# A change to a kernel

A Trainium2 kernel in raw Bass. Each change is traced through the code before it is run; then its result is given, and at the end why.

## The inputs

From the reference program:

~~~python
D_MODEL = 2048
BATCH = 1
SEQ = 256
DEPTH = 1
GDN_HEAD_DIM = 128
GDN_HEADS = D_MODEL // GDN_HEAD_DIM
GDN_WIDTH = GDN_HEADS * GDN_HEAD_DIM
CONV_K = 4
CHUNK = 64
SWA_HEAD_DIM = 64
SWA_Q_HEADS = D_MODEL // SWA_HEAD_DIM
SWA_KV_HEADS = SWA_Q_HEADS // 8
SWA_Q_WIDTH = SWA_Q_HEADS * SWA_HEAD_DIM
SWA_KV_WIDTH = SWA_KV_HEADS * SWA_HEAD_DIM
WINDOW = 128
N_BRANCH = 2
D_FF = 4 * D_MODEL
PROJ_SIZES = (3 * GDN_WIDTH, GDN_WIDTH, GDN_HEADS, GDN_HEADS, SWA_Q_WIDTH, SWA_KV_WIDTH, SWA_KV_WIDTH, N_BRANCH * D_MODEL)
D_IN = 3 * GDN_WIDTH + GDN_WIDTH + 2 * GDN_HEADS + SWA_Q_WIDTH + 2 * SWA_KV_WIDTH + N_BRANCH * D_MODEL
NORM_EPS = 1e-6
kernel_name = "hybrid_gdn_swa_gated_parallel_trunk"
_drawn_inputs = setup_inputs
def setup_inputs(seed: int = 0) -> dict:
    key = jax.random.key(seed)
    ks = jax.random.split(key, 16)
    f32 = jnp.float32
    nrm = lambda k, shape, scale: jax.random.normal(k, shape, f32) * scale
    dt = jnp.exp(jax.random.uniform(ks[5], (DEPTH, GDN_HEADS), f32, np.log(1e-3), np.log(1e-1)))
    return {
        "x": jax.random.normal(ks[0], (BATCH, SEQ, D_MODEL), f32),
        "norm1_g": 1.0 + nrm(ks[1], (DEPTH, D_MODEL), 0.02),
        "w_in": nrm(ks[2], (DEPTH, D_MODEL, D_IN), D_MODEL ** -0.5),
        "conv_w": nrm(ks[3], (DEPTH, CONV_K, 3 * GDN_WIDTH), CONV_K ** -0.5),
        "a_log": jnp.log(jax.random.uniform(ks[4], (DEPTH, GDN_HEADS), f32, 1.0, 16.0)),
        "dt_bias": dt + jnp.log(-jnp.expm1(-dt)),
        "gdn_norm_g": 1.0 + nrm(ks[6], (DEPTH, GDN_HEAD_DIM), 0.02),
        "attn_sinks": nrm(ks[7], (DEPTH, SWA_Q_HEADS), 0.5),
        "w_branch_gdn": nrm(ks[8], (DEPTH, GDN_WIDTH, D_MODEL), GDN_WIDTH ** -0.5),
        "w_branch_swa": nrm(ks[9], (DEPTH, SWA_Q_WIDTH, D_MODEL), SWA_Q_WIDTH ** -0.5),
        "w_out": nrm(ks[10], (DEPTH, D_MODEL, D_MODEL), D_MODEL ** -0.5),
        "norm2_g": 1.0 + nrm(ks[11], (DEPTH, D_MODEL), 0.02),
        "w_ff_up": nrm(ks[12], (DEPTH, D_MODEL, D_FF), D_MODEL ** -0.5),
        "w_ff_down": nrm(ks[13], (DEPTH, D_FF, D_MODEL), D_FF ** -0.5),
        "final_norm_g": 1.0 + nrm(ks[14], (D_MODEL,), 0.02),
    }
def setup_inputs(seed=0):
    import zlib
    import numpy as np
    out = dict(_drawn_inputs(seed))
    spreads = {}
    factors = {'norm1_g': 4.347,
     'gdn_norm_g': 8.0,
     'attn_sinks': 142.203,
     'norm2_g': 12.745,
     'final_norm_g': 21.416}
    for name, (base, spread) in spreads.items():
        noise = np.random.default_rng([zlib.crc32(name.encode()), seed]).standard_normal(out[name].shape)
        drawn = base * np.exp(spread * noise) if base else spread * noise
        out[name] = jnp.asarray(drawn.astype(out[name].dtype))
    for name, factor in factors.items():
        out[name] = (out[name] * factor).astype(out[name].dtype)
    return out
~~~

## The kernel

This version passes the check below. Parts that the changes do not touch are left out, as marked.

~~~python
from contextlib import ExitStack
import concourse.bass as bass
from concourse import mybir
import numpy as np
ALU = mybir.AluOpType
ACT = mybir.ActivationFunctionType
F32 = mybir.dt.float32
F32R = mybir.dt.float32r
U32 = mybir.dt.uint32
AX_X = mybir.AxisListType.X
P = 128
T = 256
NT = T // P
D = 2048
KT = D // P
DFF = 4 * D
NB = 512
HG = 4
NG = 4
C = 64
NCH = T // C
U = NT * HG
HQ = 8
CK = 2
CPO = KT // CK
RING = 4
AHEAD = 3
EPS = 1e-6
NEG = -3.0e38
LEVELS = 5
OUT_SWA = 4 * NG
OUT_MIX1 = OUT_SWA + 5
OUT_MIX2 = OUT_MIX1 + 8
OUT_WO = OUT_MIX2 + 8
OUT_FF = OUT_WO + 4
# ... lines 36 to 65 left out
SP_K, SP_Q, SP_V, SP_O, SP_DIST = (0, 3), (5, 7), (14, 16), (36, 38), 4
STEPS, HALVES = 64, 128
PAIRS, QUADS = HQ // 2, HQ // 4
SWA_MIXED, SWA_TURN = (2, 18), (13, 29)
Q = 32
UP_T, UP_HI, UP_LO = range(0, 8), 10, 13
# ... lines 72 to 77 stand in the diff
            return where.enter_context(nc.sbuf_tensor(name, shape, dt))
        def sem(name):
            return ctx.enter_context(nc.semaphore(name))
        masks = sb("masks_sb", [P, 4 * P + 16 * C])
# ... lines 82 to 86 left out
        raw = sb("raw", [P, RING, CK * NB])
        w_hi = sb("w_hi", [P, RING, CK * NB], F32R)
        w_lo = sb("w_lo", [P, RING, CK * NB], F32R)
# ... lines 90 to 93 left out
        vs = sb("vs", [P, NT, 4 * C])
        with ExitStack() as first:
            wba = sb("wba", [P, 2 * NB], F32R, first)
        with ExitStack() as mixers:
            og_hi = sb("og_hi", [P, KT, T], F32R, mixers)
            og_lo = sb("og_lo", [P, KT, T], F32R, mixers)
            with ExitStack() as gdn:
# ... lines 101 to 107 left out
                mats = sb("mats", [P, 7, U, C], where=gdn)
                solve = sb("solve", [P, U, 2, C], where=gdn)
                S = sb("S", [P, HG, P], where=gdn)
                scall = sb("scall", [P, 9 * 32], where=gdn)
                scg = sb("scg", [P, 9 * U], where=gdn)
                cwg = sb("cwg", [P, 3, HG, 4], where=gdn)
                rg = sb("rg", [P, 5, 8], where=gdn)
            with ExitStack() as swa:
                os_hi = sb("os_hi", [P, KT, T], F32R, swa)
                os_lo = sb("os_lo", [P, KT, T], F32R, swa)
                gb = sb("gb", [P, NT, NB], where=swa)
                qTs = sb("qTs", [P, 4, T], where=swa)
# ... lines 120 to 126 stand in the diff
                esink = sb("esink", [P, HQ, 2], where=swa)
        with ExitStack() as mlp:
            act_hi = sb("act_hi", [P, 32, T], F32R, mlp)
            act_lo = sb("act_lo", [P, 32, T], F32R, mlp)
            rbuf = sb("rbuf", [P, 2, NT, NB], where=mlp)
            nat = sb("nat", [P, NT, D], where=mlp)
            fgain = sb("fgain_sb", [P, D], where=mlp)
        acc = ctx.enter_context(nc.psum_tensor("acc", [P, 2, NT, NB], F32))
        J = ctx.enter_context(nc.psum_tensor("J", [P, 4, NB], F32))
        ident, tri, chunk_ones, ones = (masks[:, i * P:(i + 1) * P] for i in range(4))
        (tri64, eye64, upi, up, nlow1, nup1, *levels) = (
            masks[:, 4 * P + i * C:4 * P + (i + 1) * C] for i in range(16))
        up_level, low_level = levels[:LEVELS], levels[LEVELS:]
        fronts = [a[:, 12:16].rearrange("p a t -> p (a t)").bitcast(F32) for a in (og_hi, og_lo)]
        bounce = [nc.dram_tensor(f"bounce{i}", (P, NT * NB), F32, kind="Internal").ap() for i in range(2)]
# ... lines 142 to 147 stand in the diff
        conv_w = colp[:, 0:192].rearrange("p (k n c) -> p k n c", k=3, c=4)
        gain_cols = (colp[:, 192:192 + KT], None, colp[:, 192 + KT:192 + 2 * KT])
        gdn_gain = colp[:, 224:225]
        chunk_sel = colp[:, 225:227]
# ... lines 152 to 229 left out
        ident_in, colp_in = sem("ident_in"), sem("colp_in")
        first_in = [sem(f"first_in{c}") for c in range(2)]
        first_hi, first_lo, first_turn = (sem(n) for n in ("first_hi", "first_lo", "first_turn"))
        params_in, x_in, x_back, raw_in = sem("params_in"), [sem(f"x_in{i}") for i in range(5)], [sem(f"x_back{i}") for i in range(4)], [sem(f"raw_in{i}") for i in range(RING)]
        hi_ready, lo_ready, chunk_used = sem("hi_ready"), sem("lo_ready"), sem("chunk_used")
        ssq_x, sum_link, sum_ready, half_ready, r_x = (
            sem(n) for n in ("ssq_x", "sum_link", "sum_ready", "half_ready", "r_x"))
        turn_T, turn_hi, turn_lo = sem("turn_T"), sem("turn_hi"), sem("turn_lo")
        wba_ready, ba_done, baT_ready, ba_T, ba_link, ba_act = (
            sem(n) for n in ("wba_ready", "ba_done", "baT_ready", "ba_T", "ba_link", "ba_act"))
        g_ready, decay_done, sc_ready = sem("g_ready"), sem("decay_done"), sem("sc_ready")
        rawg_done, cw_ready, par_ready = sem("rawg_done"), sem("cw_ready"), sem("par_ready")
        front_out, front_in, front_T = sem("front_out"), sem("front_in"), sem("front_T")
        k_T32, k_out, k_in, q_T32, q_out, q_in = (sem(n) for n in ("k_T32", "k_out", "k_in", "q_T32", "q_out", "q_in"))
        v_T32, v_out, v_in, o_T32, o_out, o_in = (sem(n) for n in ("v_T32", "v_out", "v_in", "o_T32", "o_out", "o_in"))
        conv_0, conv_tap, tanh_done, silu_done = (
            sem(n) for n in ("conv_0", "conv_tap", "tanh_done", "silu_done"))
        vb_done, nsq_done, nssq_done, nr_link, nr_done, norm_done = (
            sem(n) for n in ("vb_done", "nsq_done", "nssq_done", "nr_link", "nr_done", "norm_done"))
        inv_link, beta_done, beta_rows = sem("inv_link"), sem("beta_done"), sem("beta_rows")
        nq_done = sem("nq_done")
        rows_rhs, rows_done, arg_done, exp_done, mask_done = (
            sem(n) for n in ("rows_rhs", "rows_done", "arg_done", "exp_done", "mask_done"))
        kk_done, kqp_done, kqm_done, at_ready, x0_link, xu_link, u0_ready, bt_ready, vpass, w_ready, zpass, inv_done, solve_set = (
            sem(n) for n in ("kk_done", "kqp_done", "kqm_done", "at_ready", "x0_link", "xu_link", "u0_ready", "bt_ready", "vpass", "w_ready", "zpass", "inv_done", "solve_set"))
        qt_done, qt_copied = sem("qt_done"), sem("qt_copied")
        s_ready, p1_done, rh_done, p2_done, vo_done, vq_done, o_done, p3_done = (
            sem(n) for n in ("s_ready", "p1_done", "rh_done", "p2_done", "vo_done", "vq_done", "o_done", "p3_done"))
        osq_done, ossq_done, or_done, on_done, og_hi_done, og_lo_done = (
            sem(n) for n in ("osq_done", "ossq_done", "or_done", "on_done", "og_hi_done", "og_lo_done"))
        kv_a, kv_d, kv_T, kT_done, sq_a, sq_d = (sem(n) for n in ("kv_a", "kv_d", "kv_T", "kT_done", "sq_a", "sq_d"))
# ... lines 261 to 266 stand in the diff
        relu_done, relu_sq, up_T, act_hi_done, act_lo_done = (
            sem(n) for n in ("relu_done", "relu_sq", "up_T", "act_hi_done", "act_lo_done"))
        x_added, y_dve, y_act, y_out = sem("x_added"), sem("y_dve"), sem("y_act"), sem("y_out")
        half_used, half_added, nat_ready, nat_link = (sem(n) for n in ("half_used", "half_added", "nat_ready", "nat_link"))
        block = ctx.enter_context(nc.Block())
        @block.sync
        def _(sp):
            def x_part(n):
                cols = X_COLS[n]
                sp.dma_start(xres[:, :, cols], x[:, :, cols]).then_inc(x_in[n], 16)
            for c in range(2):
                x_part(c)
                sp.dma_start(raw[:, c, 0:NB], weights[c][:, 0:NB]).then_inc(first_in[c], 16)
                sp.dma_start(raw[:, c, NB:], weights[c][:, NB:]).then_inc(raw_in[c], 16)
            for c in range(2, RING):
                x_part(c)
                sp.dma_start(raw[:, c], weights[c]).then_inc(raw_in[c], 16)
            x_part(RING)
            def front_write(k):
                w, n = divmod(k, 3)
                sp.wait_ge(rawg_done, 4 * w + n + 1)
                if k > 1:
                    sp.wait_ge(front_T, k - 1)
                sp.dma_start(bounce[k % 2], slot(n)).then_inc(front_out, 16)
            def front_read(k):
                sp.wait_ge(front_out, 16 * (k + 1))
                if k:
                    sp.wait_ge(front_T, k)
                if k > 2 and k % 3 == ITEM_Q:
                    sp.wait_ge(vb_done, k // 3)
# ... lines 297 to 301 left out
            def quarters(dst, kept, done):
                for to in range(P // Q):
                    sp.dma_start(dst[to * Q:(to + 1) * Q].rearrange("i (r f) -> i r f", r=P // Q),
                                 kept.rearrange("(r i) (p f) -> i p r f", i=Q, p=P // Q)[:, to]).then_inc(done, 16)
            def turn_back(c, g):
                if c == SP_K[0]:
                    sp.wait_ge(k_T32, g + 1)
                    sp.dma_start(k_bounce, slot(ITEM_K)).then_inc(k_out, 16)
                if c == SP_K[1]:
                    sp.wait_ge(k_out, 16 * (g + 1))
                    quarters(k_rows, k_bounce, k_in)
                if c == SP_Q[0]:
                    sp.wait_ge(q_T32, g + 1)
                    sp.dma_start(q_bounce, slot(ITEM_Q)).then_inc(q_out, 16)
                if c == SP_Q[1]:
                    sp.wait_ge(q_out, 16 * (g + 1))
                    if g:
                        sp.wait_ge(nsq_done, 2 * g)
                    quarters(q_rows, q_bounce, q_in)
                if c == SP_V[0]:
                    sp.wait_ge(v_T32, g + 1)
                    sp.dma_start(v_bounce, slot(ITEM_V)).then_inc(v_out, 16)
                if c == SP_V[1]:
                    sp.wait_ge(v_out, 16 * (g + 1))
                    quarters(v_rows, v_bounce, v_in)
                if c == SP_O[0]:
                    sp.wait_ge(o_T32, g + 1)
                    sp.dma_start(o_bounce, o_turning).then_inc(o_out, 16)
                if c == SP_O[1]:
                    sp.wait_ge(o_out, 16 * (g + 1))
                    if g < NG - 1:
                        sp.wait_ge(silu_done, 4 * g + 6)
                    quarters(o_rows(g), o_bounce, o_in)
            def groups(a, b):
                for c in range(a, b):
                    for g in range(NG):
                        turn_back(c - 4 * CPO * (g + 1), g)
                    for n in range(3):
                        for w in range(NG):
                            if c == 4 * CPO * w + SP_OUT[n]:
                                front_write(3 * w + n)
                            if c == 4 * CPO * w + SP_BACK[n]:
                                front_read(3 * w + n)
                    sp.wait_ge(lo_ready, c - RING + 1)
                    sp.dma_start(raw[:, c % RING], weights[c]).then_inc(raw_in[c % RING], 16)
            def stream(a, b):
                with sp.Fori(a, b) as q:
                    for i in range(RING):
                        sp.wait_ge(lo_ready, RING * q + (i - RING + 1))
                        sp.dma_start(raw[:, i], weights[bass.ds(RING * q + i, 1)].rearrange(
                            "a p n -> p (a n)")).then_inc(raw_in[i], 16)
            first_swa = OUT_MIX1 * CPO // RING
# ... lines 354 to 360 stand in the diff
                for n, w in enumerate(Y_DVE):
                    sp.wait_ge(y_dve, len(Y_DVE) * t + n + 1)
                    sp.dma_start(out[:, t, w], nat[:, t, w]).then_inc(y_out, 16)
            sp.wait_ge(y_out, 16 * (len(Y_DVE) + len(Y_ACT)) * NT)
        @block.tensor
        def _(pe):
            mm, tr = nc.tensor.matmul, nc.tensor.transpose
            def product(par, t, aT_hi, aT_lo, c, k, first, last):
                kt = c * CK + k
                w, tok, o = slice(k * NB, (k + 1) * NB), slice(t * P, (t + 1) * P), acc[:, par, t]
                mm(o, aT_hi[:, kt, tok], w_hi[:, c % RING, w], start=first, stop=False)
                mm(o, aT_hi[:, kt, tok], w_lo[:, c % RING, w], start=False, stop=False)
                return mm(o, aT_lo[:, kt, tok], w_hi[:, c % RING, w], start=False, stop=last)
            def by_halves(c0, par, aT_hi, aT_lo, nch):
                for t in range(NT):
                    for c in range(nch - RING, nch):
                        if t == 0:
                            pe.wait_ge(lo_ready, c0 + (c + 1))
# ... lines 379 to 381 left out
            def opening():
# ... lines 383 to 394 left out
                for c in range(2):
# ... lines 396 to 409 left out
                    pe.wait_ge(lo_ready, c + 1)
# ... lines 411 to 413 left out
            def output(c0, par, aT_hi, aT_lo, free, jobs=None, nch=CPO, h0=0, before=None, end=None, fine=None, begin=0):
                for c in range(begin, nch if end is None else end):
                    if before:
                        before(c)
                    pe.wait_ge(lo_ready, c0 + (c + 1))
# ... lines 419 to 467 left out
            def gdn_step(s, g):
                if s == PE_ROWS:
# ... lines 470 to 472 left out
                    mm(J[:, 2], chunk_ones, mat(M_B0), start=True, stop=True).then_inc(rows_done, 1)
# ... lines 474 to 496 left out
                for c in range(NCH):
# ... lines 498 to 521 left out
                    if s == PE_P3[c]:
# ... lines 523 to 525 left out
                        for m in range(2):
                            for par in range(2):
                                r = rows(par)
                                ins = mm(s_new(2 * m + par), kn3[r, 2 * c + m], VO[r, m * P:(m + 1) * P], start=True, stop=True)
                        ins.then_inc(p3_done, 1)
            def turn_q(j):
                pe.wait_ge(sq_a, j + 1)
                pe.wait_ge(sq_d, j + 1)
                for m in range(HG):
                    for t in range(NT):
                        ins = tr(J[:, m, (2 + t) * P:(3 + t) * P],
                                 xres[:, t, j * NB + m * P:j * NB + (m + 1) * P], ident)
# ... lines 538 to 551 stand in the diff
                for a in range(2):
                    for pb in range(2):
                        r = slice(pb * C, pb * C + C)
                        mm(J[:, 2 * a + pb, 0:P], qTs[r, 2 * q + a, 0:P], kT[r, j, 0:P], start=True, stop=True)
                        ins = mm(J[:, 2 * a + pb, P:3 * P], qTs[r, 2 * q + a, P:T], kT[r, j], start=True, stop=True)
                ins.then_inc(score_done, 1)
            def turn_probs():
                for a in range(2):
                    for t in range(NT):
                        for pb in range(2):
                            ins = tr(J[:, 2 * t + a, pb * P:(pb + 1) * P], prob[:, 2 * a + pb, t * P:(t + 1) * P], ident)
                ins.then_inc(p_T, 1)
            def swa_step(h, j):
                if j == 0 and h == 0:
                    turn_q(0)
                for q in range(QUADS):
                    n = QUADS * j + q
# ... lines 569 to 583 stand in the diff
                    pe.wait_ge(wba_ready, 2)
                    for kt in range(KT):
                        w = slice(kt * 64, (kt + 1) * 64)
                        o = J[0:64, 1, 0:T]
                        mm(o, wba[:, w], hT_hi[:, kt, :], start=(kt == 0), stop=False)
                        ins = mm(o, wba[:, w], hT_lo[:, kt, :], start=False, stop=(kt == KT - 1))
                    ins.then_inc(ba_done, 1)
                if h == 21:
                    pe.wait_ge(baT_ready, 1)
                    for t in range(NT):
                        for i in range(2):
                            ins = mm(J[:, 0, t * 32:(t + 1) * 32], baT[:, t * P:(t + 1) * P], eye64[0:64, i * 32:(i + 1) * 32],
# ... lines 596 to 642 left out
            for n in range(5):
                output((OUT_SWA + n) * CPO, n % 2, hT_hi, hT_lo, free5[n], kv_step, h0=16 * n,
# ... lines 645 to 650 left out
            def mix1(j):
                c0 = j * (2 * CPO) + OUT_MIX1 * CPO
                output(c0, 1, hT_hi, hT_lo, [(gate_done, j)], lambda h: swa_step(h, j), h0=0)
                output(c0 + CPO, 0, og_hi, og_lo, [(sq_a, 4), (sq_d, 4), (merged, j)], lambda h: swa_step(h, j), h0=16)
            for j in range(4):
# ... lines 656 to 662 stand in the diff
                       None if j else last_values)
                output(c0 + CPO, 0, os_hi, os_lo, [(merged, j + 4), (os_lo_done, 4 * QUADS)])
            for i in range(4):
                free = [(gate_done, 8)] if i == 0 else [(merged, 8)] if i == 1 else [(x_added, i - 1)]
                output((OUT_WO + i) * CPO, 1 - i % 2, og_hi, og_lo, free,
# ... lines 668 to 691 left out
        def _(act):
            A = nc.scalar.activation
            def split(q, k):
# ... lines 695 to 697 left out
                act.wait_ge(raw_in[slot], 16 * (q + (dq + 1)))
                if not isinstance(q, int) or RING * q + k > RING - 1:
                    act.wait_ge(chunk_used, RING * q + (k - RING + 1))
                A(w_hi[:, slot], raw[:, slot], ACT.Copy).then_inc(hi_ready, 1)
# ... lines 702 to 745 left out
            def norm_squares(g):
                act.wait_ge(k_in, 16 * (P // Q) * (g + 1))
# ... lines 748 to 752 left out
            def q_squares(g):
                act.wait_ge(q_in, 16 * (P // Q) * (g + 1))
# ... lines 755 to 757 left out
            def gdn_step(h, g):
# ... lines 759 to 790 left out
                if h == ACT_VB:
                    act.wait_ge(v_in, 16 * (P // Q) * (g + 1))
# ... lines 793 to 820 left out
                for c in range(NCH):
                    if h == ACT_VO[c]:
                        act.wait_ge(p2_done, NCH * g + (c + 1))
                        A(VO[:, 0:2 * P], J[:, 1, 0:2 * P], ACT.Copy).then_inc(vo_done, 1)
                        if c == 0:
                            A(vU[:, 0:2 * P], J[:, 3, 0:2 * P], ACT.Copy).then_inc(o_done, 1)
                        else:
                            A(VO[:, 2 * P:4 * P], J[:, 3, 0:2 * P], ACT.Copy).then_inc(vq_done, 1)
# ... lines 829 to 835 left out
            def og_step(h, g):
                if g >= 0 and h == OG_AT[g]:
                    act.wait_ge(o_in, 16 * (P // Q) * (g + 1))
                    for b in range(2):
                        for par in range(2):
                            ins = A(og_head(og_hi, g, 2 * b + par), o_turned(g, b, par), ACT.Copy, scale=gdn_gain)
                        ins.then_inc(og_hi_done, 1)
            def take_q(j):
                act.wait_ge(q_T, j + 1)
                A(qTs[:, 0:2].rearrange("p a (t q) -> p a t q", t=NT), spare(0).rearrange("p a (t q) -> p a t q", t=NT),
# ... lines 846 to 854 stand in the diff
                    take_q(0)
                for i in range(PAIRS):
                    n, a = divmod(PAIRS * j + i, 2)
# ... lines 858 to 864 stand in the diff
                            A(prob[:, w, P:2 * P], sbuf_s[:, w, P:2 * P], ACT.Exp, bias=negm[:, s, 1:2],
                              accum_out=lsum[:, s, 1:2])
                            ins = A(esink[:, s], negm[:, s], ACT.Exp, bias=sinks[:, j * HQ + s:j * HQ + s + 1])
# ... lines 868 to 882 stand in the diff
            act.wait_ge(half_ready, 1)
            A(part[:, 0, 0:1], stat[:, 4:5], ACT.Copy)
            def first_split(c, k, landed, done):
                w = slice(k * NB, (k + 1) * NB)
                act.wait_ge(landed, 16)
                A(w_hi[:, c, w], raw[:, c, w], ACT.Copy).then_inc(done, 1)
# ... lines 889 to 891 left out
            first_split(0, 1, raw_in[0], hi_ready)
            first_split(1, 0, first_in[1], first_hi)
            first_split(1, 1, raw_in[1], hi_ready)
# ... lines 895 to 899 left out
            def decay_step(h):
# ... lines 901 to 907 left out
                if h == 17:
                    act.wait_ge(params_in, 64)
                    A(wba_hi, w_ba_sb, ACT.Copy).then_inc(wba_ready, 1)
# ... lines 911 to 929 left out
            def read(q_end, ops):
                def f():
                    act.wait_ge(chunk_used, RING * q_end)
                    ops()
                return f
            def window(q0, jobs):
                for n in range(4):
                    def ops(n=n):
                        if q0 == 0 and n == 0:
                            act.wait_ge(r_x, 3)
                        if q0:
                            act.wait_ge((k_out, q_out, v_out, silu_done)[n], (4 if n == ITEM_Z else 16) * (q0 // CPO))
# ... lines 942 to 954 left out
                    output(q0 + n * (CPO // RING), jobs, read(q0 + (n + 1) * (CPO // RING), ops), h0=16 * n,
                           turned=0 if q0 == 0 and n == 0 else None)
# ... lines 957 to 977 left out
            for n in range(5):
                def ops(n=n):
                    if n == 0:
# ... lines 981 to 984 left out
                        A(vs[:, 0], acc[:, 0, 0, T:2 * T], ACT.Copy, scale=row_scale(0, 0)).then_inc(kv_a, 1)
# ... lines 986 to 999 left out
            def mix1(j):
                q = j * 4 + OUT_MIX1 * 2
                output(q, lambda h: swa_step(h, j), read(q + 2, gate(1, j)), h0=0)
                output(q + 2, lambda h: swa_step(h, j), lambda: None, h0=16)
            for j in range(4):
# ... lines 1005 to 1011 stand in the diff
                output(q + 2, None, lambda: None)
            def add_squares(n, first, dst):
                def job(h):
                    if h == 4 and n:
# ... lines 1016 to 1030 left out
            def up_job(p, kt, cnt):
                def job(h):
                    if h == UP_HI:
                        act.wait_ge(up_T, cnt)
                        A(act_hi[:, bass.ds(kt, 4), :], turned_up(p).rearrange("p (a t) -> p a t", a=4), ACT.Copy).then_inc(act_hi_done, 1)
# ... lines 1036 to 1053 left out
            for t in range(NT):
# ... lines 1055 to 1060 left out
                for i, w in enumerate(Y_ACT):
                    if i:
                        act.wait_ge(nat_link, 2 * t + 1)
                    A(nat[:, t, w], nat[:, t, w], ACT.Copy, scale=row_scale(2, t)).then_inc(y_act, 1)
# ... lines 1065 to 1067 left out
        def _(dve):
            V = nc.vector
            tt, ts, stt = V.tensor_tensor, V.tensor_scalar, V.scalar_tensor_tensor
            def split(q, k):
# ... lines 1072 to 1074 left out
                dve.wait_ge(hi_ready, RING * q + (k + 1))
                tt(w_lo[:, slot], raw[:, slot], w_hi[:, slot].bitcast(F32), ALU.subtract).then_inc(lo_ready, 1)
# ... lines 1077 to 1085 left out
            def turn(k, i):
                hi, lo = (og_hi, og_lo) if k == 1 else (hT_hi, hT_lo)
# ... lines 1088 to 1123 left out
            def take_front(n, g):
                k = 3 * g + n
                dve.wait_ge(front_in, 16 * 8 * (k + 1))
                V.transpose(front(n).rearrange("p m (b j) -> p b m j", j=Q),
                            fronts[n % 2].rearrange("p (b m i) -> p b m i", m=HG, i=Q)).then_inc(front_T, 1)
            def back_turn(a, n, done):
                V.transpose(slot(n).rearrange("p (r u i) -> p r u i", r=P // Q, u=U),
                            a.rearrange("p (u r j) -> p r u j", r=P // Q, u=U)).then_inc(done, 1)
            def gdn_step(h, g):
                if h == DVE_CW:
                    V.tensor_copy(cwg[:], conv_w[:, :, bass.ds(g * HG, HG), :]).then_inc(cw_ready, 1)
# ... lines 1135 to 1170 left out
                if h == DVE_ROWS:
                    dve.wait_ge(rows_done, g + 1)
                    tt(mat(M_V), J[:, 2].rearrange("p (u c) -> p u c", u=U), wide(scu(DCOL), C), ALU.subtract).then_inc(x0_link, 1)
# ... lines 1174 to 1176 left out
                if h == DVE_NK:
# ... lines 1178 to 1180 left out
                    V.reciprocal(rg[:, 4], rg[:, 0]).then_inc(inv_link, 1)
# ... lines 1182 to 1220 left out
                for c in range(NCH):
# ... lines 1222 to 1237 left out
                    if h == DVE_S[c]:
                        dve.wait_ge(p3_done, 3 * g + (c + 1))
                        if c == 0:
                            V.tensor_copy(S[:, 0::2], J[:, 2, 0:2 * P].rearrange("p (m e) -> p m e", m=2))
                            V.tensor_copy(S[:, 1::2], J[:, 1, 2 * P:4 * P].rearrange("p (m e) -> p m e", m=2)).then_inc(s_ready, 1)
# ... lines 1243 to 1258 left out
                if h == DVE_OT:
                    dve.wait_ge(on_done, g + 1)
                    V.transpose(o_turning.rearrange("p (q u j) -> p q u j", q=P // Q, u=U),
                                vU.rearrange("p (u q i) -> p q u i", q=P // Q, u=U)).then_inc(o_T32, 1)
            def og_step(h, g):
                if g >= 0 and h == OG_AT[g]:
                    for b in range(2):
                        dve.wait_ge(og_hi_done, 2 * g + (b + 1))
                        for par in range(2):
                            hi, lo = (og_head(o, g, 2 * b + par) for o in (og_hi, og_lo))
                            for a in range(2):
                                ins = stt(out=lo[:, :, a], in0=o_turned(g, b, par)[:, :, a], scalar=gdn_gain,
                                          in1=hi[:, :, a].bitcast(F32), op0=ALU.mult, op1=ALU.subtract)
                        ins.then_inc(og_lo_done, 1)
            def take_q(j):
                dve.wait_ge(q_T, j + 1)
# ... lines 1275 to 1285 stand in the diff
                for i in range(PAIRS):
                    pair, a = slice(2 * i, 2 * i + 2), i % 2
                    two = slice(2 * a, 2 * a + 2)
                    if h == BIAS[i]:
                        dve.wait_ge(score_done, QUADS * j + i // 2 + 1)
                        if i == 0:
                            dve.wait_ge(dist_in, 16)
                        if PAIRS * j + i > 1:
                            dve.wait_ge(exps_done, PAIRS * j + i - 1)
                        for pb in range(2):
                            ins = stt(out=sbuf_s[:, 2 * a + pb], in0=dist[:, 0:3 * P],
                                      scalar=slopes[:, j * HQ + 2 * i + pb:j * HQ + 2 * i + pb + 1],
                                      in1=J[:, 2 * a + pb, 0:3 * P], op0=ALU.mult, op1=ALU.add)
                        ins.then_inc(bias_done, 1)
                        dve.wait_ge(bias_done, PAIRS * j + (i + 1))
                        tt(sbuf_s[:, two, P:2 * P], sbuf_s[:, two, P:2 * P], sbuf_s[:, two, 2 * P:3 * P], ALU.max).then_inc(pick_link, 1)
                        dve.wait_ge(pick_link, PAIRS * j + (i + 1))
                        V.tensor_reduce(rmax[:, pair], sbuf_s[:, two, 0:2 * P].rearrange("p s (a k) -> p s a k", a=2), AX_X,
                                        ALU.max).then_inc(max_link, 1)
                        dve.wait_ge(max_link, PAIRS * j + (i + 1))
# ... lines 1306 to 1308 left out
                for i in range(PAIRS):
                    pair, a = slice(2 * i, 2 * i + 2), i % 2
                    if h == PNORM[i]:
                        dve.wait_ge(exps_done, PAIRS * j + (i + 1))
                        tt(lsum[:, pair], lsum[:, pair], esink[:, pair], ALU.add).then_inc(l_link, 1)
                        dve.wait_ge(l_link, j * HQ + (2 * i + 1))
                        V.reciprocal(lsum[:, pair], lsum[:, pair]).then_inc(l_link, 1)
                        dve.wait_ge(l_link, j * HQ + (2 * i + 2))
                        for pb in range(2):
                            for t, keys in ((0, slice(0, P)), (1, slice(P, 2 * P))):
                                ins = ts(prob[:, 2 * a + pb, keys], prob[:, 2 * a + pb, keys], lsum[:, 2 * i + pb, t:t + 1], None,
                                         ALU.mult)
# ... lines 1321 to 1339 stand in the diff
                dve.wait_ge(sum_link, k + 1)
                ts(stat[:, 0:2], stat[:, 0:2], 1.0 / D, EPS, ALU.mult, ALU.add).then_inc(sum_ready, 1)
            def turn_last(k, then=None):
                def job(h):
# ... lines 1344 to 1348 left out
            def quarter(dst, src, n):
                to, at = divmod(n, P // Q)
                return V.transpose(
# ... lines 1352 to 1366 left out
            def first_split(c, k, ready, done):
                w = slice(k * NB, (k + 1) * NB)
                dve.wait_ge(ready, c + 1)
                tt(w_lo[:, c, w], raw[:, c, w], w_hi[:, c, w].bitcast(F32), ALU.subtract).then_inc(done, 1)
            def first_block(c, k, done):
                kt = c * CK + k
                dve.wait_ge(turn_hi, c + 1)
                stt(out=hT_lo[:, kt, :], in0=J[:, c, k * T:(k + 1) * T], scalar=gain_cols[0][:, kt:kt + 1],
                    in1=hT_hi[:, kt, :].bitcast(F32), op0=ALU.mult, op1=ALU.subtract).then_inc(done, 1)
# ... lines 1376 to 1388 left out
            def decay_step(h):
                if h == 15:
                    row_sums(0)
                if h == 17:
                    dve.wait_ge(wba_ready, 1)
                    tt(wba_lo, w_ba_sb, wba_hi.bitcast(F32), ALU.subtract).then_inc(wba_ready, 1)
                if h == 20:
                    dve.wait_ge(ba_done, 1)
                    V.tensor_copy(baT, J[0:64, 1, 0:T]).then_inc(baT_ready, 1)
# ... lines 1398 to 1417 left out
                if h == 32:
                    dve.wait_ge(ba_act, 5)
                    dve.wait_ge(ba_link, 5)
                    tt(flat(K_DEC), J[:, 1, 32:64], flat(DCOL), ALU.subtract).then_inc(ba_link, 1)
                    V.memset(S[:, 0:2], 0.0).then_inc(og_lo_done, 2)
                    V.memset(S[:, 2:4], 0.0).then_inc(o_done, NCH)
# ... lines 1424 to 1438 left out
            def read(q_end, ops):
                def f():
                    dve.wait_ge(chunk_used, RING * q_end)
# ... lines 1442 to 1462 left out
            for n in range(5):
                def ops(n=n):
                    if n == 0:
# ... lines 1466 to 1469 left out
                        ts(vs[:, 1], acc[:, 0, 1, T:2 * T], row_scale(0, 1), None, ALU.mult).then_inc(kv_d, 1)
# ... lines 1471 to 1474 left out
                output(q, last_step, read(q + CPO // RING, ops), h0=16 * n)
            for j in range(4):
                q = j * 4 + OUT_MIX1 * 2
# ... lines 1478 to 1481 left out
                        ins = stt(out=xres[:, t, bass.ds(j * NB, NB)], in0=gb[:, t], scalar=1.0, in1=acc[:, 0, t],
                                  op0=ALU.add, op1=ALU.mult)
                    ins.then_inc(merged, 1)
                output(q, lambda h, j=j: swa_step(h, j), lambda: None, h0=0)
# ... lines 1486 to 1492 stand in the diff
                    dve.wait_ge(gate_done, j + 5)
                    for t in range(NT):
                        ins = stt(out=gb[:, t], in0=gb[:, t], scalar=1.0, in1=acc[:, 0, t], op0=ALU.add, op1=ALU.mult)
                    ins.then_inc(merge_link, 1)
# ... lines 1497 to 1524 left out
            def up_job(p, kt, cnt):
                def job(h):
# ... lines 1527 to 1533 left out
                    if h == UP_LO:
                        dve.wait_ge(act_hi_done, cnt)
                        tt(act_lo[:, bass.ds(kt, 4), :], turned_up(p).rearrange("p (a t) -> p a t", a=4), act_hi[:, bass.ds(kt, 4), :].bitcast(F32),
                           ALU.subtract).then_inc(act_lo_done, 1)
# ... lines 1538 to 1556 left out
            V.tensor_reduce(stat[:, 0:2], part[:, :, 0:3], AX_X, ALU.add).then_inc(sum_link, 1)
# ... lines 1558 to 1577 left out
        def _(pool):
# ... lines 1579 to 1583 left out
            pool.wait_ge(lo_ready, 4)
# ... lines 1585 to 1593 left out
            def group(g):
# ... lines 1595 to 1598 left out
                tt(mat(M_B0), wide(scu(G), C), over(tri64, U), ALU.mult).then_inc(rows_rhs, 1)
# ... lines 1600 to 1604 left out
                tt(mat(M_B0), wide(scu(BETA), C), over(eye64, U), ALU.mult).then_inc(rows_rhs, 1)
                pool.wait_ge(mask_done, 5 * g + 3)
                tt(mat(M_U), mat(M_B1), over(nup1, U), ALU.mult).then_inc(mask_done, 1)
                tt(mat(M_V), mat(M_V), wide(scu(BETA), C), ALU.mult).then_inc(mask_done, 1)
# ... lines 1609 to 1620 left out
            for b in range(4):
                pool.wait_ge(turn_T, CPO + 2 * b + 2)
# ... lines 1623 to 1651 left out
def distances():
    q, k = np.arange(P)[:, None], np.arange(P)[None, :]
    own = np.where(q >= k, k - q, NEG)
    prev = np.where(k > q, k - q - P, NEG)
    return np.concatenate([own, prev, own, q <= k], axis=1).astype(np.float32)
def kernel(**inputs):
# ... lines 1658 to 1667 left out
    stream = []
# ... lines 1669 to 1710 left out
~~~

## The check

Each version is built for the chip and then run in the instruction-level simulator with its race detector on. The run must end, and the outputs must be finite and agree with the reference within bounds. A version can fail by a data race, a semaphore race, a deadlock, NaN or inf, wrong values, a read of memory that it has not written, or a refusal by the build. The simulator fills memory that was never written with NaN and refuses most reads of bytes that still belong to an earlier tile. The race detector takes semaphore waits and drains, with what follows from them, as order. Queue order serves between TensorE's matmuls and transposes, except in the row-tile case below; on another engine it does not order a compute instruction's write after an earlier compute instruction's read, whatever the distance. It also counts as data races, when nothing orders them, two engines on one PSUM bank and 32-partition quadrant, reads included; two matmuls from different row tiles of one tiling mode into one bank and quadrant; and two Pool instructions in which different Q7 cores both read or both write the same 16 partitions, the cores being counted from each operand's start partition. A wait on an engine's compute instruction covers its earlier compute instructions. Most reads of SBUF or PSUM bytes last written under another tensor's name are refused, padding included.

## Change 1, to the kernel above

~~~diff
--- before.py
+++ after.py
@@ -72,6 +72,8 @@
 PAIR_T, PAIR_HI, PAIR_LO = range(0, 8), (10, 12), (12, 14)
 BIAS, EXPS, PNORM = (2, 5, 18, 21), (4, 7, 20, 23), (8, 11, 24, 27)
 OS_HI, OS_LO = (8, 24), (9, 25)
+CUT, LAST_QUAD = (26, 10), 4 * (HQ // 4) - 1
+SP_PROB = (14, 17)
 def hybrid_trunk(nc, x, weights, w_ba, colp_d, rowp_d, masks_d, dist_d, fgain_d, out):
     with ExitStack() as ctx:
         def sb(name, shape, dt=F32, where=ctx):
@@ -120,7 +122,9 @@
                 dist = sb("dist_sb", [P, 4 * P], where=swa)
                 sbuf_s = sb("sbuf_s", [P, 4, 3 * P], where=swa)
                 prob = sb("prob", [P, 4, 2 * P], where=swa)
-                probT = sb("probT", [P, 4, 3 * P], where=swa)
+                probT = sb("probT", [P, 4, 2 * P], where=swa)
+                prob32 = sb("prob32", [P, 8 * P], where=swa)
+                keyed = sb("keyed", [P, 8 * P], where=swa)
                 rmax = sb("rmax", [P, HQ, 2], where=swa)
                 negm = sb("negm", [P, HQ, 2], where=swa)
                 lsum = sb("lsum", [P, HQ, 2], where=swa)
@@ -142,6 +146,9 @@
         q_acc, q_tanh = (xres[:, t, KT * C:].rearrange("p (h t) -> p h t", h=HG) for t in range(NT))
         k_bounce, q_bounce, v_bounce, o_bounce = (
             nc.dram_tensor(f"{i}_bounce", (P, U * P), F32, kind="Internal").ap() for i in "kqvo")
+        p_bounce = nc.dram_tensor("p_bounce", (P, 8 * P), F32, kind="Internal").ap()
+        keyed_q = keyed[:].rearrange("k (r w t i) -> k w t r i", r=P // Q, w=4, t=NT)
+        last_cut = prob32[:].rearrange("k (w n) -> k w n", w=4)
         k_rows, q_rows = (xres[:, t, 0:U * P] for t in range(NT))
         k_tanh, v_rows = k_rows.rearrange("p (h t) -> p h t", h=HG), fronts[1]
         o_turning = vb[:].rearrange("p t n -> p (t n)")
@@ -261,6 +268,7 @@
         dist_in, q_T, qT_a, qT_d = (sem(n) for n in ("dist_in", "q_T", "qT_a", "qT_d"))
         score_done, bias_done, pick_link, max_link, negm_done, exps_done = (
             sem(n) for n in ("score_done", "bias_done", "pick_link", "max_link", "negm_done", "exps_done"))
+        p_T32, p_out, p_in = sem("p_T32"), sem("p_out"), sem("p_in")
         p_T, pT_copied, own_cut, prev_cut, pv_done, l_link, prob_done = (sem(n) for n in ("p_T", "pT_copied", "own_cut", "prev_cut", "pv_done", "l_link", "prob_done"))
         os_hi_done, os_lo_done = sem("os_hi_done"), sem("os_lo_done")
         gate_done, merged, merge_link = sem("gate_done"), sem("merged"), sem("merge_link")
@@ -354,7 +362,22 @@
             groups(RING, RING * first_swa + SP_DIST)
             sp.wait_ge(og_lo_done, 2 * NG + 2)
             sp.dma_start(dist[:], dist_d).then_inc(dist_in, 16)
-            stream(first_swa + SP_DIST // RING, OUT_FF * CPO // RING)
+            def turn_probs(c):
+                for n in range(LAST_QUAD):
+                    if c == CPO * n + SP_PROB[0]:
+                        sp.wait_ge(p_T32, n + 1)
+                        sp.dma_start(p_bounce, prob32[:]).then_inc(p_out, 16)
+                    if c == CPO * n + SP_PROB[1]:
+                        sp.wait_ge(p_out, 16 * (n + 1))
+                        if n:
+                            sp.wait_ge(pv_done, n)
+                        quarters(keyed, p_bounce, p_in)
+            first_mixed, last_mixed = OUT_MIX1 * CPO, OUT_MIX2 * CPO + 2 * RING
+            for c in range(RING * first_swa + SP_DIST, last_mixed):
+                turn_probs(c - first_mixed)
+                sp.wait_ge(lo_ready, c - RING + 1)
+                sp.dma_start(raw[:, c % RING], weights[c]).then_inc(raw_in[c % RING], 16)
+            stream(last_mixed // RING, OUT_FF * CPO // RING)
             sp.dma_start(fgain[:], fgain_d).then_inc(dist_in, 16)
             stream(OUT_FF * CPO // RING, N_CHUNKS // RING)
             for t in range(NT):
@@ -538,14 +561,24 @@
                 ins.then_inc(q_T, 1)
             def values(n):
                 j = n // QUADS
-                pe.wait_ge(pT_copied, n + 1)
-                pe.wait_ge(prev_cut, n + 1)
+                if n < LAST_QUAD:
+                    pe.wait_ge(p_in, 16 * (P // Q) * (n + 1))
+                    pe.wait_ge(prev_cut, n + 1)
+                pe.wait_ge(os_lo_done, min(n, LAST_QUAD - 1))
+                at = 3 * P if n < LAST_QUAD else 2 * P
                 for a in range(2):
                     for t in range(NT):
                         for s in range(t + 1):
                             for pb in range(2):
-                                ins = mm(J[pb * C:(pb + 1) * C, 2 * a + t, 3 * P:4 * P], vs[:, s, j * C:(j + 1) * C],
-                                         probT[:, 2 * a + pb, (t + s) * P:(t + s + 1) * P], start=(s == 0), stop=(s == t))
+                                w = 2 * a + pb
+                                o = J[pb * C:(pb + 1) * C, 2 * a + t, at:at + P]
+                                if n == LAST_QUAD:
+                                    turned = last_cut[:, w, s * P:(s + 1) * P] if t else prob[:, w, 0:P]
+                                elif t:
+                                    turned = probT[:, w, s * P:(s + 1) * P]
+                                else:
+                                    o, turned = o.rearrange("d (r i) -> d r i", i=Q), keyed_q[:, w, 0]
+                                ins = mm(o, vs[:, s, j * C:(j + 1) * C], turned, start=(s == 0), stop=(s == t))
                 ins.then_inc(pv_done, 1)
             def scores(n):
                 j, q = divmod(n, QUADS)
@@ -569,15 +602,20 @@
                     if h == SWA_MIXED[q]:
                         pe.wait_ge(qT_a, j + 1)
                         pe.wait_ge(qT_d, j + 1)
+                        if n > 1:
+                            values(n - 2)
                         if n:
-                            values(n - 1)
+                            pe.wait_ge(bias_done, 2 * n)
                         scores(n)
                     if h == SWA_TURN[q]:
-                        pe.wait_ge(prob_done, 2 * n + 2)
-                        pe.wait_ge(os_lo_done, n)
-                        if q == QUADS - 1 and j < 3:
+                        if n == LAST_QUAD:
+                            pe.wait_ge(prob_done, 2 * n + 2)
+                            pe.wait_ge(os_lo_done, n - 1)
+                            turn_probs()
+                        elif q == QUADS - 1:
+                            pe.wait_ge(bias_done, 2 * n + 2)
+                            pe.wait_ge(os_lo_done, n - 1)
                             turn_q(j + 1)
-                        turn_probs()
             def decay_step(h):
                 if h == 19:
                     pe.wait_ge(params_in, 64)
@@ -656,7 +694,10 @@
                 mix1(j)
             def last_values(h):
                 if h == SWA_MIXED[0]:
-                    values(4 * QUADS - 1)
+                    pe.wait_ge(pT_copied, 1)
+                    pe.wait_ge(prev_cut, LAST_QUAD + 1)
+                    values(LAST_QUAD - 1)
+                    values(LAST_QUAD)
             for j in range(4):
                 c0 = j * (2 * CPO) + OUT_MIX2 * CPO
                 output(c0, 1, hT_hi, hT_lo, [(gate_done, j + 4)],
@@ -846,9 +887,12 @@
                   ACT.Copy).then_inc(qT_a, 1)
             def take_values(n):
                 act.wait_ge(pv_done, n + 1)
-                act.wait_ge(bias_done, min(2 * n + 4, 4 * PAIRS))
+                act.wait_ge(bias_done, min(2 * n + 6, 4 * PAIRS))
+                if n == LAST_QUAD - 1:
+                    act.wait_ge(pv_done, n + 2)
+                at = 3 * P if n < LAST_QUAD else 2 * P
                 for a in range(2):
-                    ins = A(os_hi[:, 2 * n + a].rearrange("p (t q) -> p t q", t=NT), J[:, 2 * a:2 * a + 2, 3 * P:4 * P], ACT.Copy)
+                    ins = A(os_hi[:, 2 * n + a].rearrange("p (t q) -> p t q", t=NT), J[:, 2 * a:2 * a + 2, at:at + P], ACT.Copy)
                 ins.then_inc(os_hi_done, 1)
             def swa_step(h, j):
                 if j == 0 and h == 0:
@@ -858,7 +902,7 @@
                     if h == EXPS[i]:
                         act.wait_ge(negm_done, PAIRS * j + (i + 1))
                         if n:
-                            act.wait_ge(p_T, n)
+                            act.wait_ge(p_T32, n)
                         for pb in range(2):
                             s, w = 2 * i + pb, 2 * a + pb
                             A(prob[:, w, 0:P], sbuf_s[:, w, 0:P], ACT.Exp, bias=negm[:, s, 0:1], accum_out=lsum[:, s, 0:1])
@@ -868,15 +912,14 @@
                         ins.then_inc(exps_done, 1)
                 for q in range(QUADS):
                     n = QUADS * j + q
-                    if h == OS_HI[q] and n:
-                        take_values(n - 1)
+                    if h == OS_HI[q] and n > 1:
+                        take_values(n - 2)
                     if h == SWA_TURN[q]:
-                        act.wait_ge(p_T, n + 1)
-                        if n:
-                            act.wait_ge(pv_done, n)
-                        A(probT[:, :, 0:P].rearrange("p (a b) q -> p a b q", a=2),
-                          J[:, 0:2, 0:2 * P].rearrange("p a (b q) -> p a b q", b=2), ACT.Copy).then_inc(pT_copied, 1)
-                        if q == QUADS - 1 and j < 3:
+                        if n == LAST_QUAD:
+                            act.wait_ge(p_T, 1)
+                            A(prob[:, :, 0:P].rearrange("p (a b) q -> p a b q", a=2),
+                              J[:, 0:2, 0:2 * P].rearrange("p a (b q) -> p a b q", b=2), ACT.Copy).then_inc(pT_copied, 1)
+                        elif q == QUADS - 1:
                             take_q(j + 1)
             act.dma_start(masks[:, 0:P], masks_d[:, 0:P]).then_inc(ident_in, 16)
             act.dma_start(colp[:, 192:], colp_d[:, 192:]).then_inc(colp_in, 16)
@@ -1005,7 +1048,8 @@
                 mix1(j)
             def last_values(h):
                 if h == OS_HI[0]:
-                    take_values(4 * QUADS - 1)
+                    take_values(LAST_QUAD - 1)
+                    take_values(LAST_QUAD)
             for j in range(4):
                 q = j * 4 + OUT_MIX2 * 2
                 output(q, turn_pair(1, j - 1) if j else last_values, read(q + 2, gate(1, j + 4)))
@@ -1275,11 +1319,23 @@
                 V.tensor_copy(qTs[:, 2:4].rearrange("p a (t q) -> p a t q", t=NT),
                               spare(1).rearrange("p a (t q) -> p a t q", t=NT)).then_inc(qT_d, 1)
             def take_values(n):
-                dve.wait_ge(os_hi_done, n + 1)
+                dve.wait_ge(os_hi_done, n + 1 if n < LAST_QUAD - 1 else LAST_QUAD + 1)
                 for a in range(2):
                     hi, lo = (o[:, 2 * n + a].rearrange("p (t q) -> p t q", t=NT) for o in (os_hi, os_lo))
-                    ins = tt(lo, J[:, 2 * a:2 * a + 2, 3 * P:4 * P], hi.bitcast(F32), ALU.subtract)
+                    at = 3 * P if n < LAST_QUAD else 2 * P
+                    ins = tt(lo, J[:, 2 * a:2 * a + 2, at:at + P], hi.bitcast(F32), ALU.subtract)
                 ins.then_inc(os_lo_done, 1)
+            def cut_step(n):
+                if 0 <= n < LAST_QUAD:
+                    dve.wait_ge(p_in, 16 * (P // Q) * (n + 1))
+                    if n:
+                        dve.wait_ge(pv_done, n)
+                    turned = keyed_q[:, :, 1]
+                    prev, cut = (probT[:, :, i * P:(i + 1) * P].rearrange("p w (r i) -> p w r i", i=Q) for i in range(2))
+                    own = dist[:, 3 * P:4 * P].rearrange("p (r i) -> p r i", i=Q).unsqueeze(1).broadcast_to([P, 4, P // Q, Q])
+                    tt(cut, turned, own, ALU.mult).then_inc(own_cut, 1)
+                    dve.wait_ge(own_cut, n + 1)
+                    tt(prev, turned, cut, ALU.subtract).then_inc(prev_cut, 1)
             def swa_step(h, j):
                 if j == 0 and h == 0:
                     take_q(0)
@@ -1321,19 +1377,28 @@
                         ins.then_inc(prob_done, 1)
                 for q in range(QUADS):
                     n = QUADS * j + q
-                    if h == OS_LO[q] and n:
-                        take_values(n - 1)
+                    if h == OS_LO[q] and n > 1:
+                        take_values(n - 2)
                     if h == SWA_TURN[q]:
-                        dve.wait_ge(p_T, n + 1)
-                        dve.wait_ge(pv_done, n)
-                        turned = J[:, 2:4, 0:2 * P].rearrange("p a (b q) -> p a b q", b=2)
-                        cut = probT[:].rearrange("p (a b) q -> p a b q", a=2)
-                        own = dist[:, 3 * P:4 * P].unsqueeze(1).unsqueeze(1).broadcast_to([P, 2, 2, P])
-                        tt(cut[:, :, :, 2 * P:3 * P], turned, own, ALU.mult).then_inc(own_cut, 1)
-                        dve.wait_ge(own_cut, n + 1)
-                        tt(cut[:, :, :, P:2 * P], turned, cut[:, :, :, 2 * P:3 * P], ALU.subtract).then_inc(prev_cut, 1)
-                        if q == QUADS - 1 and j < 3:
-                            take_q(j + 1)
+                        if n == LAST_QUAD:
+                            dve.wait_ge(p_T, 1)
+                            dve.wait_ge(p_out, 16 * n)
+                            turned = J[:, 2:4, 0:2 * P].rearrange("p a (b q) -> p a b q", b=2)
+                            cut = last_cut.rearrange("p (a b) q -> p a b q", a=2)
+                            own = dist[:, 3 * P:4 * P].unsqueeze(1).unsqueeze(1).broadcast_to([P, 2, 2, P])
+                            tt(cut[:, :, :, P:2 * P], turned, own, ALU.mult).then_inc(own_cut, 1)
+                            dve.wait_ge(own_cut, n + 1)
+                            tt(cut[:, :, :, 0:P], turned, cut[:, :, :, P:2 * P], ALU.subtract).then_inc(prev_cut, 1)
+                        else:
+                            dve.wait_ge(prob_done, 2 * n + 2)
+                            if n:
+                                dve.wait_ge(p_out, 16 * n)
+                            V.transpose(prob32[:].rearrange("p (r u i) -> p r u i", r=P // Q, u=8),
+                                        prob[:].rearrange("p w n -> p (w n)").rearrange("p (u r j) -> p r u j", r=P // Q, u=8)).then_inc(p_T32, 1)
+                            if q == QUADS - 1:
+                                take_q(j + 1)
+                    if h == CUT[q]:
+                        cut_step(n if q == 0 else n - 2)
             def row_sums(k):
                 dve.wait_ge(ssq_x, 4 * k + 8)
                 V.tensor_reduce(stat[:, 0:2], part[:, :, 0:4], AX_X, ALU.add).then_inc(sum_link, 1)
@@ -1486,7 +1551,8 @@
                 output(q + 2, lambda h, j=j: swa_step(h, j), read(q + 4, merge), h0=16)
             def last_values(h):
                 if h == OS_LO[0]:
-                    take_values(4 * QUADS - 1)
+                    take_values(LAST_QUAD - 1)
+                    take_values(LAST_QUAD)
             for j in range(4):
                 q = j * 4 + OUT_MIX2 * 2
                 def merge(j=j):
~~~

### Trace

1. The hunks, in order.
- Constants: `CUT = (26, 10)`, `LAST_QUAD = 4*2-1 = 7`, `SP_PROB = (14, 17)`.
- SBUF: `probT` shrinks to `[P,4,256]`; `prob32` and `keyed` are new, 4096 B per partition each.
- DRAM: `p_bounce`; views `keyed_q` and `last_cut`.
- Semaphores: `p_T32`, `p_out`, `p_in`.
- SP: one write and four reads per quad 0 to 6; an unrolled range replaces part of `stream`.
- PE: `values` takes operands from `keyed`, `probT`, or for quad 7 `prob`/`last_cut`, and runs two quads late; PE `turn_probs` only for quad 7.
- ACT: `take_values` lag and waits, `EXPS` waits on `p_T32`, and quad 7 copies into `prob`.
- DVE: `cut_step`, a 32x32 transpose, quad 7 cut into `prob32`, lagged `take_values`.

2. Space. The swa stack is 16384·2 + 4096 (`gb`) + 4096 (`qTs`) + 2048 + 6144 + 4·4096 + 4·64 = 65792 B. With `og_hi` and `og_lo` (32768) that is 98560 B. The mlp stack is 65536 + 8192 + 16384 + 8192 = 98304 B and already fits. Growth over it is at most 256 B. Printed tensors outside add 6144 + 49152 + 2048; with `xres` and `hT` inferred from use (16384 + 32768) the sum is 205056 B against about 208 KiB, leaving about 7,800 B for `kT` and small parameters. Their declarations are left out; `colp` is about 0.9 KiB. No overflow shows.

3. Are the bytes safe to reuse? `prob32` and `keyed` lie over former gdn bytes. Their first writer is DVE after bias, which waits `dist_in`, which SP issues after `og_lo_done` 10. Later, `fgain` sits exactly on swa offsets 57344 to 65536, which are `prob32` and `keyed`. Its DMA follows `lo_ready` waits near `OUT_FF*CPO`. Those splits need `hi_ready`, which needs `chunk_used` from PE instructions after `last_values`. Ordered.

4. Does the layout come out right? DVE gives `prob32[32R+a, 256r+32u+b] = prob[32R+b, 128u+32r+a]`, with u = 2w+t. `quarters` puts `kept[32R+i, 256to+f]` at `dst[32to+i, 256R+f]`. So `keyed[key, 256R+32u+b]` holds the probability of query 32R+b at that key. `keyed_q`, `k (r w t i) -> k w t r i`, reads exactly this. For t = 0 the output is split `d (r i)`, also 4x32. For t = 1, `cut` goes to columns P:2P (s = 1, own keys) and `prev` to 0:P (s = 0), matching `probT[:, w, s * P:(s + 1) * P]`. The mask is `q <= k` with partition = key, right for own keys.

5. Operand legality. `keyed_q[:, :, 1]` has free steps 64, 256, 1: three free dimensions. The Trainium skill's Vector scalar-operand page gives `s3s3d3_tt` three 3-D patterns, and its SBUF page keeps the partition count apart from the step pairs, so three free dimensions fit. Both inputs start at partition 0. The PE moving operand is fp32 with 128 columns; its output stays in one bank.

6. SP range. `first_swa` = 21·8/4 = 42, so the loop starts at 172, and `last_mixed` = 29·8+8 = 240, divisible by 4. No chunk is skipped. Relative c runs 4 to 71; the last job is n = 6 at 48+17 = 65. The load wait `c - RING + 1` equals the one in `stream`.

7. DMA order. Write n waits `p_T32` n+1. Can it overwrite `p_bounce` while read n-1 runs? DVE cuts go 0 (j=0, h=26), 1 (j=1, h=10), 2 (j=1, h=26), up to 6 (j=3, h=26). Transposes are at h = 13 and 29. So `cut_step(n-1)`, with its wait on `p_in` 64n, precedes transpose n. Closed. Transpose n also waits `p_out` 16n before rewriting `prob32`. Read n waits `pv_done` n, and values(n-1) waited `prev_cut` n, so both users of `keyed` are finished. The four DMAs sharing `p_in` are waited only at a full 64, and no next batch starts earlier, so the skill's warning on shared counts does not bite.

8. Could it hang? With 16 h values per 8 chunks, `cut_step(0)` sits near relative chunk 13. Its read is issued before load 17, after load 16, which needs `lo_ready` for chunks through 12. With `AHEAD` = 3, DVE needs at most chunk 16 there. The split placement inside `output` is left out, but the printed constants agree. Read n (c = 8n+17) waits values(n-1), placed near 8n+9. Middle trip n = 3: read at 41, values(2) near 33, cut 3 near 37. Last, n = 6: read at 65, values(5) near 57, cut 6 near 61, before which load 64 needs only chunks through 60. PE's `last_values` is near 65 and its read precedes load 65. No cycle appears.

9. Is PE free to write the banks in values(n-2), ahead of `wait_ge(bias_done, 2 * n)`? n = 2: `qT_a` 2 follows turn_q(1), which waited `bias_done` 4. n = 3: values(1) waits `os_lo_done` 1; ACT's `take_values(0)` waited `bias_done` 6. For n = 7, values(5) waits `os_lo_done` 5, and `take_values(4)` waited `bias_done` 14. Each equals 2n, so no DVE bias read shares the bank.

10. After scores(n), ACT `take_values(n-2)` waits `min(2(n-2)+6, 16)` = 2n+2, both biases of quad n. DVE waits `os_hi_done`. The next PE access waits: values(n-1) for `os_lo_done` n-1, or turn_q the same. scores leaves columns 3P:4P alone, and `start` clears bits, not data. At n = 1 no values runs, and scores(1) waits `bias_done` 2.

11. SBUF reuse. EXPS of quad n waits `p_T32` n, so the previous transpose has read `prob`; n = 7 needs 7, and transposes 0 to 6 supply it. `cut_step(n)` waits `pv_done` n before writing `probT`. `own_cut` n+1 orders product before subtraction.

12. Quad 7. PE waits `prob_done` 16 and `os_lo_done` 6, the latter from take_values(5) at h = 25. ACT reads banks 0 and 1, DVE banks 2 and 3. ACT overwrites `prob` only after `p_T` 1. DVE waits `p_out` 112 before rewriting `prob32`; seven writes give it. `own_cut` and `prev_cut` reach 8. `last_values` waits `pT_copied` 1 and `prev_cut` 8, then values(6) at 3P and values(7) at 2P. Both need `os_lo_done` 6. ACT waits `pv_done` 8 before its first read; DVE waits `os_hi_done` 8 before either, so no two engines share a bank. The later output waits `os_lo_done` 8, as reached.

13. Weighing. Every suspicion closes on a printed wait. The riskiest access is values(n-2) writing all four J banks before the printed bias wait; `act.wait_ge(bias_done, min(2 * n + 6, 4 * PAIRS))` closes it through `os_lo_done`. Remaining risk is in the left-out `output` placement and the small space growth. The forecast is a pass.

Verdict before the run: it passes the check (chance of passing: 84 in 100).

### Result

The version passed the check. It also gave the right result on a Trainium2 chip.

## Why change 1 passed

A near version failed with a data race:

~~~text
PsumBankConflict: PSUM bank conflict (core 0): PE WRITE(J) and the earlier Activation READ(J) both use PSUM bank 4, partitions 0-31, and nothing orders them: the earlier instruction is Activation instruction #763 and engine PE is only synchronized with Activation instructions through #762.
Prior Instruction I-11078 : ACT Activation wait:S[p_T]>=1 out=[dt.float32@prob_set:[[1024, 128], [256, 4], [1, 128]]] in=[dt.float32@J_set:[[2048, 128], [512, 2], [1, 256]], 0, 1, 0] func=ActivationFunctionType.Copy  update:S[pT_copied]++1
[cut]
~~~

From that version to this one:

~~~diff
--- before.py
+++ after.py
@@ -564,7 +564,5 @@
                 if n < LAST_QUAD:
                     pe.wait_ge(p_in, 16 * (P // Q) * (n + 1))
-                else:
-                    pe.wait_ge(pT_copied, 1)
-                pe.wait_ge(prev_cut, n + 1)
+                    pe.wait_ge(prev_cut, n + 1)
                 pe.wait_ge(os_lo_done, min(n, LAST_QUAD - 1))
                 at = 3 * P if n < LAST_QUAD else 2 * P
@@ -697,4 +695,6 @@
             def last_values(h):
                 if h == SWA_MIXED[0]:
+                    pe.wait_ge(pT_copied, 1)
+                    pe.wait_ge(prev_cut, LAST_QUAD + 1)
                     values(LAST_QUAD - 1)
                     values(LAST_QUAD)
~~~

The easiest place to break is the tail. PE's `turn_probs` for quad 7 fills columns 0:2P of all four `J` banks. ACT then copies `J[:, 0:2, 0:2 * P]` into `prob`, and DVE cuts `J[:, 2:4, 0:2 * P]`. `values(LAST_QUAD - 1)` follows on PE and writes all four banks at 3P:4P. The columns differ, but the Trainium skill's PSUM page and the check both count bank and quadrant, reads included.

This version puts `pe.wait_ge(pT_copied, 1)` and `pe.wait_ge(prev_cut, LAST_QUAD + 1)` before both calls. They cover ACT's read and DVE's two reads.

In the near version `pT_copied` was waited only in the `else` branch, for n = 7. `values(6)` waited `p_in` 448, `prev_cut` 7 and `os_lo_done` 6, none of which follows the quad 7 copy. The message names that copy: I-11078, waiting `p_T`, reading `J`, updating `pT_copied`. `acc` fills four banks, so bank 4 is the first bank of `J`. The PE write is not identified by id; it is likely the first matmul of `values(6)`. None of those three waits follows DVE's quad 7 reads either; no message shows that pair, and the split placement that could order it is left out.

The trace in hindsight. The forecast was right. Step 12 decided it: ACT on banks 0 and 1, DVE on 2 and 3, and `pT_copied` 1 with `prev_cut` 8 ahead of `values(6)`. Step 13 ranked another access as riskiest; the near version failed at the one closed in step 12. Recounting gives 65792 and 98560 B, the range 172 to 240, `p_in` in batches of 64, `p_out` 112 and the bias counts 2n and 2n+2, as written. Step 3 is false about `keyed`: its first writer is SP's `quarters`, not DVE. The reuse is still ordered, because that DMA waits `p_out` 16, whose write waits `p_T32` 1, after DVE's bias and its `dist_in` wait. Step 13 is too general: for n = 2, `values(0)` waits `os_lo_done` 0, and the access is closed by `turn_q(1)`'s `bias_done` 4 through `qT_a`, as step 9 says. The other steps hold against the printed code. Step 2 inferred `xres` and `hT` and lacked small declarations; step 8 rested on the left-out split placement in `output`. The pass settles both doubts: the build found room and the run ended.

To carry over. When matmul groups are deferred so that two run back to back, check that the waits for other engines' reads of the shared PSUM banks stand before the first group, even where the columns differ.
